# A change to a kernel

A Trainium2 kernel in raw Bass. Each change is traced through the code before it is run; then its result is given, and at the end why.

## The inputs

From the reference program:

~~~python
D_MODEL = 1024
BATCH = 1
SEQ = 256
DEPTH = 2
GRID_W = 64
MEM_LEN = 256
HEAD_DIM = 64
DA_HEADS = 4
DA_VDIM = 2 * HEAD_DIM
DA_QK = DA_HEADS * 2 * HEAD_DIM
DA_V = DA_HEADS * DA_VDIM
Q_BLOCK = 128
NA_HEADS = 8
NA_W = NA_HEADS * HEAD_DIM
NA_WIN_ROWS = 8
NA_WIN_COLS = 16
NA_QCOLS = 16
NA_KCOLS = 32
SC_W = 512
SC_K = 3
N_BRANCH = 3
BRANCH_W = 512
IN_SPLITS = (DA_QK, DA_QK, DA_V, NA_W, NA_W, NA_W, SC_W, SC_W, SC_W, N_BRANCH * D_MODEL)
IN_COLS = 7680
XA_HEADS = 4
XA_DIM = D_MODEL // XA_HEADS
D_FF = 2816
FFN_K = 3
ROPE_THETA = 10000.0
LN_EPS = 1e-5
D_MIX = D_MODEL
GLA_HEADS = 4
GLA_DK = 64
GLA_DV = 128
GLA_QK = GLA_HEADS * GLA_DK
GLA_WIDTH = GLA_HEADS * GLA_DV
GLA_LOWRANK = 16
GLA_TAU = 16.0
GLA_CHUNK = 64
SSD_HEADS = 8
SSD_HEADDIM = 64
SSD_WIDTH = SSD_HEADS * SSD_HEADDIM
SSD_GROUPS = 2
SSD_STATE = 64
SSD_BC = SSD_GROUPS * SSD_STATE
SSD_CONV = 4
SSD_CONV_DIM = SSD_WIDTH + 2 * SSD_BC
SSD_CHUNK = 128
D_FF_2 = 3584
N_EXPERTS = 8
TOP_K = 2
EPS = 1e-6
def setup_inputs(seed=0):
    out = dict(first_inputs(seed))
    for name, value in second_inputs(seed + 1).items():
        if name != "x":
            out[name + "_2"] = value
    return out
def setup_inputs(seed=0):
    import zlib
    import numpy as np
    out = dict(_drawn_inputs(seed))
    spreads = {}
    factors = {'lam_q1': 3.766,
     'lam_q2': 4.191,
     'lam_k2': 5.825,
     'subln_g': 8.0,
     'rpb': 8.0,
     'ffn_conv_b': 7.385,
     'norm1_w_2': 3.745,
     'gla_a_b_2': 5.076,
     'gla_norm_w_2': 8.0,
     'conv_b_2': 6.269,
     'ssd_norm_w_2': 26.762,
     'norm2_w_2': 3.473,
     'final_norm_w_2': 23.072,
     'd_skip_2': 30.057}
    for name, (base, spread) in spreads.items():
        noise = np.random.default_rng([zlib.crc32(name.encode()), seed]).standard_normal(out[name].shape)
        drawn = base * np.exp(spread * noise) if base else spread * noise
        out[name] = __import__('jax').numpy.asarray(drawn.astype(out[name].dtype))
    for name, factor in factors.items():
        out[name] = (out[name] * factor).astype(out[name].dtype)
    return out
~~~

## The kernel

This version passes the check below. Parts that the changes do not touch are left out, as marked.

~~~python
import math
from contextlib import ExitStack, contextmanager
import numpy as np
import concourse.bass as bass
from concourse import mybir
F32 = mybir.dt.float32
F32R = mybir.dt.float32r
ALU = mybir.AluOpType
ACT = mybir.ActivationFunctionType
AX = mybir.AxisListType
P = 128
TOK = 256
D = 1024
KD = D // P
DEPTH = 2
ALPHA = (2.0 * DEPTH) ** 0.25
SLOTS = 9
CH = 2048
CW = CH // KD
FF1, FF2 = 2816, 3584
# ... lines 21 to 23 left out
WK = CH // EC
# ... lines 25 to 30 left out
FIRST = {(kind, s): 2 * n for n, (kind, s) in enumerate(EXPERT_PARTS)}
# ... lines 32 to 38 left out
    def __init__(self, eng, own, given=()):
        self.eng, self.own, self.last = eng, own, own
        self.here, self.followed = {s.name: 1 for s in given}, set()
    def now(self, sem):
        return self.here.get(sem.name, 0)
    def bump(self, sem, by=1):
        self.followed.add(sem.name)
        self.here[sem.name] = self.here.get(sem.name, 0) + by
    def next(self, sem, by=1):
        self.bump(sem, by)
        return self.now(sem)
    def count(self, sem):
        self.last = sem if sem is not None else self.own
        self.bump(self.last)
        return self.last
# ... lines 54 to 67 left out
A_LNG, A_LNB, A_SUB, A_SCW, A_FF, A_LAM0, A_LAM1, A_LAMV = 0, 24, 48, 49, 61, 149, 150, 151
A_ALL = A_LAMV + 256
B_N1, B_N2, B_ADA, B_AB, B_GN, B_CW, B_CB, B_DTB, B_ALOG, B_DS, B_SN = 0, 8, 16, 64, 66, 67, 91, 97, 105, 113, 117
B_ALL = B_SN + 4
# ... lines 72 to 104 stand in the diff
BAD = []
def program(nc, io):
    w_in, w_branch, w_mix, xa_q, xa_kv, xa_o, ffn_in, ffn_out = (
        io[n] for n in ("w_in", "w_branch", "w_mix_out", "xa_q", "xa_kv", "xa_o", "ffn_w_in", "ffn_w_out"))
    with ExitStack() as ctx:
# ... lines 110 to 113 left out
        def sem(name):
            return ctx.enter_context(nc.semaphore(name))
        def tiles(ap, k):
            return ap.rearrange("p (k t) -> p k t", k=k)
# ... lines 118 to 122 left out
        xT = sb("xT", KD, TOK)
        work = sb("work", 2 * CH)
        yT = tiles(work[:, 0:CH], KD)
        merged = tiles(work[:, CH:2 * CH], KD)
        bias = work[:, 0:3072].rearrange("p (h j c) -> p h j c", h=8, j=6)
# ... lines 128 to 132 left out
        kb = sb("kb", 4, TOK)
        gates = sb("gates", 24, TOK)
        flat = gates[:, :, :].rearrange("p n t -> p (n t)")
# ... lines 136 to 142 left out
        par = sb("par", A_ALL)
        par2 = [par[:, l * B_ALL:(l + 1) * B_ALL] for l in range(DEPTH)]
        std = sb("std", TOK)
# ... lines 146 to 151 left out
        mods = sb("mods", DEPTH, 48)
# ... lines 153 to 197 left out
        ident = const[:, C_ID:C_ID + P]
# ... lines 199 to 201 left out
        eps1, eps2, one = (const[:, c:c + 1] for c in (C_EPS1, C_EPS2, C_ONE))
        banks = ctx.enter_context(nc.psum_tensor("bank", [P, 8, 512], F32))
        bank = [banks[:, b, :] for b in range(8)]
# ... lines 205 to 217 left out
        seg = flat[:, CH:2 * CH].rearrange("p (c h t) -> p c h t", c=2, h=8)
# ... lines 219 to 224 stand in the diff
        esilu, eact = flat[:, 0:EC], flat[:, 1024:1024 + EC]
        both = tiles(bank[6], ETILES)
        slots = const[:, C_IOTA:C_IOTA + P]
        w_loaded = [sem(f"w_loaded{s}") for s in range(6)]
        w_used = [sem(f"w_used{s}") for s in range(6)]
        bank_full = [sem(f"bank_full{b}") for b in range(8)]
        bank_free = [sem(f"bank_free{b}") for b in range(8)]
# ... lines 232 to 241 stand in the diff
        heads_ready, merged_ready, lam_dot, lam_exp = sem("heads_ready"), sem("merged_ready"), sem("lam_dot"), sem("lam_exp")
        sub_squares, sub_std, gates_ready = sem("sub_squares"), sem("sub_std"), sem("gates_ready")
# ... lines 244 to 251 left out
        down_done, x_hi_ready, x_lo_ready = sem("down_done"), sem("x_hi_ready"), sem("x_lo_ready")
# ... lines 253 to 268 left out
        chunk_hi, chunk_lo, chunk_done, src_ready, src_hi, src_lo = (
            sem(n) for n in ("chunk_hi", "chunk_lo", "chunk_done", "src_ready", "src_hi", "src_lo"))
# ... lines 271 to 317 left out
        def _(sp):
# ... lines 319 to 342 left out
            for l in range(DEPTH):
                with f.trip(LAYERS[l]):
                    parts = [(w_in[l], c) for c in range(6)]
# ... lines 346 to 352 stand in the diff
                        if (l, i) == (0, 1):
# ... lines 354 to 390 left out
        def _(pool):
# ... lines 392 to 396 left out
            pool.wait_ge(x_hi_ready, 1)
            pool.dma_start(memT[:, :, :], kpn(io["memT"])).then_inc(mem_in, 16)
            for l in range(DEPTH):
                src = io["rpb"][l].rearrange("h j i -> (h j i)")
# ... lines 401 to 407 stand in the diff
                w, c = io["ada_w_2"][n // 24], n % 24
                pool.dma_start(tiles(ring_tail[:, n % 3, :], KD), kpn(w)[:, :, c * CW:(c + 1) * CW]).then_inc(ada_loaded[n % 3], 16)
            for l in range(DEPTH):
                with f.trip(LAYERS[l]):
# ... lines 412 to 414 left out
                    pool.dma_start(par[:, :], io["par1"][l]).then_inc(par_in, 16)
                    for side in range(2):
                        for h in range(8):
                            at = io["windows"][l, :, h, 1 - side:7 - side, 63:127]
# ... lines 419 to 426 stand in the diff
            f.bump(x_ready)
            for l in range(DEPTH):
# ... lines 429 to 436 left out
        def _(pe):
# ... lines 438 to 448 left out
            def piece(t, pieces, ready):
                if t == 6:
                    pe.wait_ge(ready, f.next(ready))
                elif t % 2 == 0:
                    pe.wait_ge(pieces, f.next(pieces))
# ... lines 454 to 477 left out
            def three_normed(b, i, mixer=False):
                def before(p, t, j):
                    ready = (x_hi_ready, x_lo_ready, None)[p]
                    if ready is not None and t % 2 == 0 and j == 0:
                        pe.wait_ge(ready, pieces_of(ready))
                three(b, i, xs, order=passes(range(KD), (0,)) + passes(range(6), (2,)) + passes(range(KD), (1,)) + passes((6, 7), (2,)),
                      before=before, mixer=mixer)
# ... lines 485 to 498 left out
            def modulation(at, folds, first, full=False):
                for n in folds:
                    for j in range(2):
                        ins = nc.tensor.matmul(bank[at][:, 2 * (n - first) + j:2 * (n - first) + j + 1], fold(n)[:, j * P:(j + 1) * P], one,
                                               start=True, stop=True)
                if full:
                    ins.then_inc(mods_full, 1)
            def taken(b):
                pe.wait_ge(bank_free[b], f.now(bank_free[b]))
            def mean_piece(q, at=5):
                for t in (2 * q, 2 * q + 1):
                    mm(bank[at][:, 0:TOK], ones[:, :], yT[:, t, :], t == 0, t == KD - 1,
                       mean_ready if t == KD - 1 else None)
            def var_piece(q, at=4):
# ... lines 513 to 518 stand in the diff
            def norm_var(at=4, idle=(5, 8), rest=None):
                idle_products(idle[0])
                for q in range(4):
                    var_piece(q, at)
                if rest is not None:
                    rest()
                idle_products(idle[1])
            def turn_probs(u, n):
                pe.wait_ge(probs_ready, f.next(probs_ready))
                b = 4 + u % 2
                open_bank(b)
# ... lines 530 to 599 left out
            for l in range(DEPTH):
                with f.trip(LAYERS[l]):
# ... lines 602 to 661 left out
                    def late(sem, value, t0):
                        def before(p, t, j):
                            if (p, t, j) == (0, t0, 0):
                                pe.wait_ge(sem, value)
# ... lines 666 to 686 stand in the diff
                        for m in range(2):
# ... lines 688 to 701 left out
                                       probsT[:, n % 2, m, t, :], t == 0, t == 1, bank_full[b] if j and t else None)
# ... lines 703 to 708 stand in the diff
                    turn_probs(1, 4)
                    taken(3)
# ... lines 711 to 723 left out
                    for n in range(4):
                        if n == 0:
# ... lines 726 to 748 stand in the diff
                    norm_var()
                else:
                    modulation(3, range(29, 33), 24)
                    norm_var(0, (0, 8), lambda: modulation(3, range(33, 36), 24, True))
                    pe.wait_ge(mods_taken, DEPTH + 2)
                three_normed(0, 0, mixer=True)
# ... lines 755 to 912 left out
                else:
                    pe.wait_ge(router_in, 16)
# ... lines 915 to 921 stand in the diff
# ... lines 922 to 1040 left out
        def _(dve):
# ... lines 1042 to 1046 left out
            def take(b, dst, src=None):
                dve.wait_ge(bank_full[b], f.next(bank_full[b]))
                v.tensor_copy(dst, pairs(b) if src is None else src).then_inc(f.count(bank_free[b]), 1)
            def norm_centre(at=5):
                dve.wait_ge(mean_ready, f.next(mean_ready))
                for q in range(4):
                    y = yT[:, 2 * q:2 * q + 2, :]
                    v.tensor_tensor(y, y, spread(bank[at][:, 0:TOK], 2), ALU.subtract).then_inc(f.count(centred), 1)
            def low_part(l, i):
                n, at = (4 if 30 <= i < 42 else 8) * CW, SLOT_OF[i % 4]
                dve.wait_ge(chunk_hi, CHUNKS * l + i + 1)
                v.tensor_tensor(ring_low[:, at, 0:n], ring(at)[:, 0:n], highs[i % 3][:, 0:n].bitcast(F32), ALU.subtract).then_inc(chunk_lo, 1)
# ... lines 1059 to 1063 left out
            def normed(src, gains, biases=None, halves=(x_hi, x_lo), covered=None):
                hi, lo = halves
                dve.wait_ge(std_ready, f.next(std_ready))
                v.reciprocal(std[:, :], std[:, :]).then_inc(f.count(inv_ready), 1)
                if covered is not None:
                    covered()
                dve.wait_ge(inv_ready, f.now(inv_ready))
                for k in range(KD):
                    v.scalar_tensor_tensor(yT[:, k, :], src[:, k, :], gains[:, k:k + 1], std[:, :],
                                           ALU.mult, ALU.mult).then_inc(f.count(scaled if k % 2 else vector_step), 1)
                for q in range(4 if biases is not None else 0):
                    dve.wait_ge(x_hi_ready, f.next(x_hi_ready))
# ... lines 1076 to 1081 stand in the diff
                v.tensor_copy(mods[:, l, at:at + width], bank[b][:, column:column + width]).then_inc(mods_taken, 1)
# ... lines 1083 to 1118 left out
            def split_low(which, i, n, order=None):
                dve.wait_ge(ffn_hi, ffn_base[which] + (i if order is None else order) + 1)
                if i == 3 * n - 1:
                    dve.wait_ge(ffn_done, ffn_base[which] + i + 2 - DEPTH_HI)
                v.tensor_tensor(ffn_low(i, n), ring(ffn_slot(i, n)), w_hi[:, i % DEPTH_HI, :].bitcast(F32), ALU.subtract).then_inc(ffn_lo, 1)
# ... lines 1124 to 1135 left out
            norm_centre()
            low_part(0, 0)
# ... lines 1138 to 1143 stand in the diff
                        dve.wait_ge(par_in, f.next(par_in, 16))
                        lv = par[:, A_LAMV:A_LAMV + 256].rearrange("p (a b d) -> p a b d", a=2, b=2)
# ... lines 1146 to 1234 left out
                    for n in range(4):
                        for br in range(3):
# ... lines 1237 to 1244 left out
                            if br:
                                dve.wait_ge(f.last, f.now(f.last))
                                m = merged[:, 2 * n:2 * n + 2, :]
                                v.tensor_tensor(m, m, dst, ALU.add).then_inc(f.count(src_ready if br == 2 else vector_step), 1)
                            if br == 0 and n:
                                mix_low(n - 1)
# ... lines 1251 to 1279 stand in the diff
                    take(2, ka[:, 0:2, :])
                    low_part(l, 55)
# ... lines 1282 to 1290 left out
                    for h in range(4):
                        b, part = 2 + h % 2, slice(2 * h, 2 * h + 2)
                        f.bump(bank_full[b])
                        dve.wait_ge(src_hi, 12 * l + 9 + h)
# ... lines 1295 to 1311 stand in the diff
                        dve.wait_ge(gate_full[p], f.next(gate_full[p]))
# ... lines 1313 to 1317 left out
                        for j in range(2):
                            v.scalar_tensor_tensor(conva[:, p, j, 1:TOK], g[:, j, 0:TOK - 1], ffp[:, 4 * j:4 * j + 1],
                                                   conva[:, p, j, 1:TOK], ALU.mult, ALU.add).then_inc(f.count(vector_step), 1)
                        dve.wait_ge(f.last, f.now(f.last))
                        for j in range(2):
# ... lines 1323 to 1329 stand in the diff
                        else:
                            mixer_low(0, i)
# ... lines 1332 to 1348 stand in the diff
            def add_gated(l, which, n, b, done):
# ... lines 1350 to 1668 left out
        def _(eng):
            f = Follow(eng, scalar_step, free)
            a = nc.scalar
            def take(b, dst, src=None):
                eng.wait_ge(bank_full[b], f.next(bank_full[b]))
                a.copy(dst, tiles(bank[b][:, :], 2) if src is None else src).then_inc(f.count(bank_free[b]), 1)
# ... lines 1675 to 1681 left out
            def high_part(l, i):
                n, at = (4 if 30 <= i < 42 else 8) * CW, SLOT_OF[i % 4]
                loads[at] += 16
                eng.wait_ge(w_loaded[at], loads[at])
                if i >= 3:
                    eng.wait_ge(chunk_done, CHUNKS * l + i - 2)
                elif l:
                    eng.wait_ge(*((folded, 12 * l), (down_done, 10 * l + 1), (ffn_summed, 4 * l - 3))[i])
                a.copy(highs[i % 3][:, 0:n], ring(at)[:, 0:n]).then_inc(chunk_hi, 1)
# ... lines 1691 to 1701 left out
            def kept(biases):
                for k in range(KD):
                    ins = a.activation(xT[:, k, :], yT[:, k, :], ACT.Identity, bias=biases[:, k:k + 1])
                ins.then_inc(f.count(x_ready), 1)
            def norm(eps, src, before, each=True, at=4, covered=(None, None), more=False, same=False, between=()):
# ... lines 1707 to 1717 left out
                eng.wait_ge(var_ready, f.next(var_ready))
                a.activation(std[:, :], bank[at][:, 0:TOK], ACT.Sqrt, bias=eps).then_inc(f.count(std_ready), 1)
                if covered[1] is not None:
# ... lines 1721 to 1726 stand in the diff
                    for k in (2 * q, 2 * q + 1):
                        ins = a.activation(dst[:, k, :], yT[:, k, :], ACT.Identity, bias=biases[:, k:k + 1])
                    ins.then_inc(f.count(done if q == 3 else pieces), 1)
# ... lines 1730 to 1765 left out
            norm(eps1, yT, centred, covered=(lambda: high_part(0, 1), None))
# ... lines 1767 to 1772 stand in the diff
                    f.bump(bank_free[4])
# ... lines 1774 to 1822 left out
                    for c in range(12):
# ... lines 1824 to 1828 left out
                        if c in (2, 5, 8):
# ... lines 1830 to 1845 stand in the diff
# ... lines 1846 to 1866 left out
# ... lines 1867 to 1875 stand in the diff
                    dense(l, silu_conv, FF1 // CW, 12 * l, 12)
                    for i in range(3):
                        if l + 1 < DEPTH:
# ... lines 1879 to 1890 stand in the diff
            f.bump(x_ready, -1)
            for l in range(DEPTH):
# ... lines 1893 to 1979 left out
                else:
                    def high(e, c, done):
                        if done > 0:
# ... lines 1983 to 1989 stand in the diff
                    a.activation(pair[:, 0:2], pair[:, 0:2], ACT.Exp).then_inc(f.count(pair_exp), 1)
# ... lines 1991 to 2003 left out
                    def outputs():
                        for n in range(2):
                            a.copy(ye_hi[:, n * 512:(n + 1) * 512], bank[4 + n]).then_inc(ye_ready, 1)
# ... lines 2007 to 2045 left out
                    with eng.If(eng.value_load(crowded[0:1, 0:1], min_val=0, max_val=1) > 0):
# ... lines 2047 to 2053 stand in the diff
    for m in range(P):
# ... lines 2055 to 2113 left out
        for at, value in ((B_N1, columns(np.asarray(i["norm1_w_2"])[l])), (B_N2, columns(np.asarray(i["norm2_w_2"])[l])),
                          (B_ADA, columns(np.asarray(i["ada_b_2"])[l])), (B_AB, columns(np.asarray(i["gla_a_b_2"])[l])),
                          (B_GN, columns(np.asarray(i["gla_norm_w_2"])[l])), (B_CW, columns(np.asarray(i["conv_w_2"])[l])),
                          (B_CB, columns(np.asarray(i["conv_b_2"])[l])), (B_DTB, rows(np.asarray(i["dt_bias_2"])[l])),
                          (B_ALOG, rows(np.asarray(i["a_log_2"])[l])),
                          (B_DS, columns(np.repeat(np.asarray(i["d_skip_2"])[l], 64))),
# ... lines 2120 to 2126 left out
def kernel(**inputs):
# ... lines 2128 to 2131 left out
    io = {n: nc.dram_tensor(f"in_{n}", a.shape, F32, kind="ExternalInput").ap() for n, a in arrays.items()}
    io["out"] = nc.dram_tensor("outT", (D, TOK), F32, kind="ExternalOutput").ap()
    io["windows"] = nc.dram_tensor("windows", (DEPTH, 64, 8, 7, 127), F32, kind="Internal").ap()
# ... lines 2135 to 2137 left out
~~~

## The check

Each version is built for the chip and then run in the instruction-level simulator with its race detector on. The run must end, and the outputs must be finite and agree with the reference within bounds. A version can fail by a data race, a semaphore race, a deadlock, NaN or inf, wrong values, a read of memory that it has not written, or a refusal by the build. The simulator fills memory that was never written with NaN and refuses most reads of bytes that still belong to an earlier tile.

## Change 1, to the kernel above

~~~diff
--- before.py
+++ after.py
@@ -72,33 +72,33 @@
 LAYER1 = {
     "act_hi_ready0": 6, "act_hi_ready1": 5, "act_ready0": 6, "act_ready1": 5, "ada_loaded0": 64, "ada_loaded1": 64,
     "ada_loaded2": 64, "ada_loaded3": 32, "ada_loaded4": 48, "ada_loaded5": 32, "ada_loaded6": 48, "ada_loaded7": 48,
-    "ada_loaded8": 48, "bank_free0": 20, "bank_free1": 19, "bank_free2": 15, "bank_free3": 15, "bank_free4": 12,
-    "bank_free5": 11, "bank_free6": 14, "bank_free7": 14, "bank_full0": 20, "bank_full1": 19, "bank_full2": 15,
-    "bank_full3": 15, "bank_full4": 12, "bank_full5": 11, "bank_full6": 14, "bank_full7": 14, "bias_in": 256,
-    "centred": 12, "conv_ready0": 6, "conv_ready1": 5, "down_done": 10, "exp_ready": 20, "ffn_loaded0": 96,
+    "ada_loaded8": 48, "bank_free0": 19, "bank_free1": 18, "bank_free2": 16, "bank_free3": 16, "bank_free4": 12,
+    "bank_free5": 11, "bank_free6": 14, "bank_free7": 14, "bank_full0": 19, "bank_full1": 18, "bank_full2": 16,
+    "bank_full3": 16, "bank_full4": 12, "bank_full5": 11, "bank_full6": 14, "bank_full7": 14, "bias_in": 256,
+    "conv_ready0": 6, "conv_ready1": 5, "down_done": 10, "exp_ready": 20, "ffn_loaded0": 96,
     "ffn_loaded1": 96, "ffn_loaded2": 96, "ffn_loaded3": 80, "ffn_loaded4": 80, "ffn_loaded5": 80, "ffn_summed": 4,
     "fold_step": 0, "folded": 12, "gate_full0": 6, "gate_full1": 5, "gates_ready": 12, "heads_ready": 1,
-    "inv_ready": 3, "lam_dot": 1, "lam_exp": 1, "mean_ready": 3, "mixer_in": 2,
+    "inv_ready": 3, "lam_dot": 1, "lam_exp": 1, "mixer_in": 2,
     "mod_ready": 24, "mod_scaled": 24, "par_in": 16, "peak_ready": 20, "probs_ready": 20, "product_ready0": 6,
-    "product_ready1": 5, "scalar_step": 2, "scaled": 12, "silu_ready0": 6, "silu_ready1": 5,
-    "squares_ready": 12, "src_ready": 5, "std_ready": 3, "sub_squares": 1, "sub_std": 1, "summed": 4, "up_full0": 6,
-    "up_full1": 5, "var_ready": 3, "vector_step": 164, "w_loaded0": 240, "w_loaded1": 240, "w_loaded3": 256,
+    "product_ready1": 5, "scalar_step": 2, "silu_ready0": 6, "silu_ready1": 5,
+    "src_ready": 5, "std_ready": 3, "y_turned": 12, "x_turned": 12, "xn_first": 6, "xn_second": 6, "sub_squares": 1, "sub_std": 1, "summed": 4, "x_half": 3, "up_full0": 6,
+    "up_full1": 5, "var_ready": 3, "vector_step": 182, "w_loaded0": 240, "w_loaded1": 240, "w_loaded3": 256,
     "w_loaded4": 256, "w_used0": 21, "w_used1": 21, "w_used2": 6, "w_used3": 21, "w_used4": 21, "w_used5": 5,
-    "x_hi_ready": 12, "x_lo_ready": 12, "x_pieces": 6, "x_ready": 3,}
+    "x_hi_ready": 12, "x_lo_ready": 12, "x_ready": 3,}
 LAYER1B = {
     "act_hi_ready0": 6, "act_hi_ready1": 5, "act_ready0": 6, "act_ready1": 5, "ada_loaded0": 64, "ada_loaded1": 64,
     "ada_loaded2": 64, "ada_loaded3": 32, "ada_loaded4": 48, "ada_loaded5": 32, "ada_loaded6": 48, "ada_loaded7": 48,
-    "ada_loaded8": 48, "bank_free0": 20, "bank_free1": 19, "bank_free2": 15, "bank_free3": 15, "bank_free4": 12,
-    "bank_free5": 11, "bank_free6": 14, "bank_free7": 14, "bank_full0": 20, "bank_full1": 19, "bank_full2": 15,
-    "bank_full3": 15, "bank_full4": 12, "bank_full5": 11, "bank_full6": 14, "bank_full7": 14, "bias_in": 256,
-    "centred": 12, "conv_ready0": 6, "conv_ready1": 5, "down_done": 10, "exp_ready": 20, "ffn_loaded0": 96,
+    "ada_loaded8": 48, "bank_free0": 19, "bank_free1": 18, "bank_free2": 16, "bank_free3": 16, "bank_free4": 12,
+    "bank_free5": 11, "bank_free6": 14, "bank_free7": 14, "bank_full0": 19, "bank_full1": 18, "bank_full2": 16,
+    "bank_full3": 16, "bank_full4": 12, "bank_full5": 11, "bank_full6": 14, "bank_full7": 14, "bias_in": 256,
+    "conv_ready0": 6, "conv_ready1": 5, "down_done": 10, "exp_ready": 20, "ffn_loaded0": 96,
     "ffn_loaded1": 96, "ffn_loaded2": 96, "ffn_loaded3": 80, "ffn_loaded4": 80, "ffn_loaded5": 80, "ffn_summed": 4,
     "fold_step": 0, "folded": 12, "gate_full0": 6, "gate_full1": 5, "gates_ready": 12, "heads_ready": 1,
-    "inv_ready": 3, "lam_dot": 1, "lam_exp": 1, "mean_ready": 3, "mixer_in": 2,
+    "inv_ready": 3, "lam_dot": 1, "lam_exp": 1, "mixer_in": 2,
     "mod_ready": 24, "mod_scaled": 24, "par_in": 16, "peak_ready": 20, "probs_ready": 20, "product_ready0": 6,
-    "product_ready1": 5, "scalar_step": 2, "scaled": 12, "silu_ready0": 6, "silu_ready1": 5,
-    "squares_ready": 12, "src_ready": 5, "std_ready": 3, "sub_squares": 1, "sub_std": 1, "summed": 4, "up_full0": 6,
-    "up_full1": 5, "var_ready": 3, "vector_step": 160, "w_loaded0": 240, "w_loaded1": 240, "w_loaded3": 256,
+    "product_ready1": 5, "scalar_step": 2, "silu_ready0": 6, "silu_ready1": 5,
+    "src_ready": 5, "std_ready": 3, "y_turned": 12, "x_turned": 12, "xn_first": 6, "xn_second": 6, "sub_squares": 1, "sub_std": 1, "summed": 4, "x_half": 2, "up_full0": 6,
+    "up_full1": 5, "var_ready": 3, "vector_step": 178, "w_loaded0": 240, "w_loaded1": 240, "w_loaded3": 256,
     "w_loaded4": 256, "w_used0": 21, "w_used1": 21, "w_used2": 6, "w_used3": 21, "w_used4": 21, "w_used5": 5,
     "x_hi_ready": 8, "x_lo_ready": 8, "x_pieces": 3, "x_ready": 3,}
 LAYERS = (LAYER1, LAYER1B)
@@ -219,6 +219,13 @@
         xw = kb[:, 0:2, :].rearrange("p k t -> p (k t)")
         dtraw, dtabs, dt, aexp, wtail = (small[:, c:c + n] for c, n in ((0, 16), (16, 16), (32, 16), (48, 8), (56, 8)))
         logit, best, placef, pair = small[:, 0:16], small[:, 16:32], small[:, 32:48], small[:, 48:56]
+        stats = std[:, 0:48].rearrange("p (j q s) -> p j q s", j=2, q=4)
+        moments = std[:, 48:52].rearrange("p (j c) -> p j c", j=2)
+        dev, rinv, shift = (std[:, c:c + 2] for c in (52, 54, 56))
+        xn = tiles(flat[:, 0:CH], 2)
+        mix_banks, xa_banks, ffn_banks = (((4, 5), (6, 7)), (4, 6, 5, 7)), (((4, 5), (6, 7)), (2, 3, 4, 5)), (((0, 1), (3, 4)), (5, 6, 7, 4))
+        def feature(k, out_of):
+            return bank[out_of[k // 2]][:, (k % 2) * TOK:(k % 2 + 1) * TOK]
         htok = work[:, CH:2 * CH].rearrange("p (t d) -> p t d", t=2)
         share = small[:, 57:58]
         select, weigh = (tiles(kb[:, i, :], 2) for i in range(2))
@@ -232,10 +239,11 @@
         tensor_step, vector_step, scalar_step, pool_step = (sem(n + "_step") for n in ("tensor", "vector", "scalar", "pool"))
         inputs_in, mem_in, par_in, bias_in, par2_in = (sem(n) for n in ("inputs_in", "mem_in", "par_in", "bias_in", "par2_in"))
         windows_out, const_in = sem("windows_out"), sem("const_in")
-        x_ready, y_ready, mean_ready, centred = sem("x_ready"), sem("y_ready"), sem("mean_ready"), sem("centred")
-        x_pieces, y_pieces = sem("x_pieces"), sem("y_pieces")
+        x_ready, mean_ready, centred = sem("x_ready"), sem("mean_ready"), sem("centred")
+        x_pieces = sem("x_pieces")
         squares_ready, var_ready, std_ready = sem("squares_ready"), sem("var_ready"), sem("std_ready")
         summed, added, inv_ready, scaled = (sem(n) for n in ("summed", "added", "inv_ready", "scaled"))
+        y_turned, x_turned, xn_first, xn_second, x_half = (sem(n) for n in ("y_turned", "x_turned", "xn_first", "xn_second", "x_half"))
         answer_ready = sem("answer_ready")
         mixer_in, peak_ready, exp_ready, probs_ready = (
             sem("mixer_in"), sem("peak_ready"), sem("exp_ready"), sem("probs_ready"))
@@ -346,7 +354,8 @@
                     for k in range(24):
                         parts.append((w_in[l], 6 + k if k < 12 else 18 + gate_rows(k) // 2))
                     parts += [(w_branch[l, b], n) for n in range(4) for b in (2, 0, 1)]
-                    parts += [(w_mix[l], n) for n in range(4)] + [(xa_kv[l], n) for n in range(4)] + [(xa_q[l], n) for n in range(4)]
+                    parts += [(w_mix[l], n) for n in range(4)]
+                    parts += [(w, n) for first in (0, 2) for w in (xa_kv[l], xa_q[l]) for n in (first, first + 1)]
                     parts += [(xa_kv[l], n) for n in range(4, 8)] + [(xa_o[l], n) for n in range(4)]
                     for i, (w, c) in enumerate(parts):
                         load(kpn(w)[:, :, c * CW:(c + 1) * CW], SLOT_OF[i % 4])
@@ -401,7 +410,6 @@
                 pool.dma_start(io["windows"][l].rearrange("c h j i -> c (h j i)"),
                                bass.AP(src.tensor, src.offset, [[0, 64], [1, 8 * 7 * 127]])).then_inc(windows_out, 16)
             pool.wait_ge(windows_out, 16 * DEPTH)
-            f.bump(mean_ready)
             def fetch(n, first):
                 if n >= first + 3:
                     pool.wait_ge(folded, n - 2)
@@ -419,8 +427,8 @@
                             src = bass.AP(at.tensor, at.offset, [[8 * 7 * 127 - 1, 64], [127, 6], [1, 64]])
                             pool.wait_ge(chunk_done, CHUNKS * l + 3 + (8 * side + h) * 10 // 16)
                             pool.dma_start(bias[64 * side:64 * side + 64, h], src).then_inc(bias_in, 16)
-                    pool.wait_ge(mean_ready, f.now(mean_ready) + 2)
-                    f.bump(mean_ready, 3)
+                    pool.wait_ge(y_turned, f.now(y_turned) + 8)
+                    f.bump(y_turned, 12)
                     for n in range(12 * l, 12 * l + 12):
                         fetch(n, 12 * l)
             pool.wait_ge(x_ready, f.now(x_ready) + 1)
@@ -513,6 +521,24 @@
                 pe.wait_ge(squares_ready, f.next(squares_ready))
                 for t in (2 * q, 2 * q + 1):
                     mm(bank[at][:, 0:TOK], ones[:, :], squares[:, t, :], t == 0, t == KD - 1, var_ready if t == KD - 1 else None)
+            def flipped(out, src, done=None):
+                ins = nc.tensor.transpose(out, src, ident)
+                if done is not None:
+                    ins.then_inc(f.count(done), 1)
+                elif spent:
+                    ins.then_inc(f.count(w_used[spent.pop()]), 1)
+            def piece_turned(q, into):
+                for j in range(2):
+                    for t in range(2):
+                        at = (q % 2) * TOK + t * P
+                        flipped(bank[into[j][q // 2]][:, at:at + P], yT[:, 2 * q + t, j * P:(j + 1) * P], y_turned if j and t else None)
+            def turned_back(out_of):
+                for h in range(2):
+                    pe.wait_ge(xn_first, f.next(xn_first))
+                    pe.wait_ge(xn_second, f.next(xn_second))
+                    for k in range(4 * h, 4 * h + 4):
+                        for j in range(2):
+                            flipped(feature(k, out_of)[:, j * P:(j + 1) * P], xn[:, j, k * P:(k + 1) * P], x_turned if k % 2 and j else None)
             def idle_products(n, b=7):
                 for _ in range(n):
                     nc.tensor.matmul(bank[b][:, :], zeros[:, 0:P], zeros[:, :], start=True, stop=True)
@@ -666,21 +692,26 @@
                         return before
                     pe.wait_ge(src_lo, 8 * l + 6)
                     three(0, 42, xs, order=passes(range(6)) + passes((6, 7)), before=late(src_lo, 8 * l + 7, 6))
+                    for b in range(4, 8):
+                        taken(b)
                     for n in range(1, 4):
                         three(n, 42 + n, xs)
+                        taken(n - 1)
+                        piece_turned(n - 1, mix_banks[0])
                     mem = (mem_hi, mem_lo)
+                    def last_piece(p, t, j):
+                        if (p, t, j) == (0, 4, 0):
+                            taken(3)
+                            piece_turned(3, mix_banks[0])
+                    def back_within(p, t, j):
+                        if (p, t, j) == (0, 4, 0):
+                            turned_back(mix_banks[1])
                     pe.wait_ge(src_lo, 8 * l + 8)
-                    three(0, 46, mem)
-                    taken(3)
-                    for q in range(4):
-                        mean_piece(q)
-                    three(1, 47, mem)
-                    for q in range(4):
-                        var_piece(q)
-                    three(2, 48, mem)
-                    three(3, 49, mem)
-                    three_normed(0, 50)
-                    three(1, 51, xs)
+                    three(2, 46, mem, before=last_piece)
+                    three(3, 47, mem, before=back_within)
+                    three_normed(0, 48)
+                    three(1, 49, xs)
+                    three(2, 50, mem)
                     def memory_scores(u):
                         b = u % 2
                         open_bank(b)
@@ -703,6 +734,7 @@
                     taken(1)
                     memory_scores(0)
                     memory_scores(1)
+                    three(3, 51, mem)
                     three(2, 52, xs)
                     turn_probs(0, 4)
                     three(3, 53, xs)
@@ -726,23 +758,32 @@
                             three(0, 58, xs, order=passes(range(4)) + passes(range(4, 8)), before=late(bank_free[3], values_in, 4))
                         else:
                             three(n, 58 + n, xs)
+                        if n == 1:
+                            for b in range(4, 8):
+                                taken(b)
                         if n:
                             taken(n - 1)
-                            mean_piece(n - 1)
+                            piece_turned(n - 1, xa_banks[0])
                     taken(3)
-                    mean_piece(3)
-                    norm_var()
+                    piece_turned(3, xa_banks[0])
+                    idle_products(7, 1)
+                    turned_back(xa_banks[1])
+                    idle_products(2, 1)
                     folds = range(12 * l, 12 * l + 12)
                     def first_columns():
                         pe.wait_ge(folded, 12 * (l + 1))
                         modulation(2, folds[0:5], 12 * l)
                     ffn(l, FF1 // CW, first_columns)
+                    f.bump(var_ready, 3)
                     modulation(2, folds[5:8], 12 * l)
                     for q in range(4):
                         pe.wait_ge(summed, f.next(summed))
-                        mean_piece(q, 3)
-                    modulation(2, folds[8:10], 12 * l)
-                    norm_var(idle=(0, 8), rest=lambda: modulation(2, folds[10:12], 12 * l, True))
+                        piece_turned(q, ffn_banks[0])
+                    modulation(2, folds[8:12], 12 * l, True)
+                    idle_products(3)
+                    turned_back(ffn_banks[1])
+                    if l + 1 < DEPTH:
+                        idle_products(2, 1)
             for l in range(DEPTH):
                 if l == 0:
                     pe.wait_ge(mods_taken, DEPTH)
@@ -915,7 +956,7 @@
                     w = router_w
                     open_bank(0)
                     for t in range(KD):
-                        piece(t, y_pieces, y_ready)
+                        piece(t, x_pieces, x_pieces)
                         for j in range(2):
                             mm(bank[0][:, 8 * j:8 * j + 8], yT[:, t, j * P:(j + 1) * P], w[:, t, :], (t, j) == (0, 0), t == KD - 1,
                                bank_full[0] if (j, t) == (1, KD - 1) else None, skip_group_check=True)
@@ -1076,6 +1117,40 @@
                     for k in (2 * q, 2 * q + 1):
                         v.scalar_tensor_tensor(lo[:, k, :], yT[:, k, :], biases[:, k:k + 1], hi[:, k, :].bitcast(F32),
                                                ALU.add, ALU.subtract).then_inc(f.count(x_lo_ready if k % 2 else vector_step), 1)
+            def piece_moments(q, into):
+                dve.wait_ge(y_turned, f.next(y_turned))
+                for j in range(2):
+                    src = bank[into[j][q // 2]][:, (q % 2) * TOK:(q % 2 + 1) * TOK]
+                    v.bn_stats(stats[:, j, q, :], src).then_inc(f.count(vector_step), 1)
+            def inverted():
+                dve.wait_ge(f.last, f.now(f.last))
+                for j in range(2):
+                    v.bn_aggr(moments[:, j, :], std[:, 24 * j:24 * j + 24]).then_inc(f.count(var_ready if j else vector_step), 1)
+                dve.wait_ge(std_ready, f.next(std_ready))
+                v.reciprocal(rinv, dev).then_inc(f.count(vector_step), 1)
+                dve.wait_ge(f.last, f.now(f.last))
+                v.scalar_tensor_tensor(shift, moments[:, :, 0], -1.0, rinv, ALU.mult, ALU.mult).then_inc(f.count(inv_ready), 1)
+            def first_normalised(into):
+                dve.wait_ge(inv_ready, f.now(inv_ready))
+                for h in range(2):
+                    v.tensor_scalar(xn[:, 0, 512 * h:512 * h + 512], bank[into[0][h]][:, :], rinv[:, 0:1], shift[:, 0:1],
+                                    ALU.mult, ALU.add).then_inc(f.count(xn_first), 1)
+            def lows(gains, biases, out_of, halves):
+                hi, lo = halves
+                for q in range(4):
+                    f.bump(x_turned)
+                    if q < 2:
+                        dve.wait_ge(x_turned, f.now(x_turned))
+                        for k in (2 * q, 2 * q + 1):
+                            v.tensor_scalar(xT[:, k, :], feature(k, out_of), gains[:, k:k + 1], biases[:, k:k + 1],
+                                            ALU.mult, ALU.add).then_inc(f.count(vector_step), 1)
+                        dve.wait_ge(f.last, f.now(f.last))
+                    else:
+                        kept_in = (x_half, x_ready)[q - 2]
+                        dve.wait_ge(kept_in, f.next(kept_in))
+                    dve.wait_ge(x_hi_ready, f.next(x_hi_ready))
+                    part = slice(2 * q, 2 * q + 2)
+                    v.tensor_tensor(lo[:, part, :], xT[:, part, :], hi[:, part, :].bitcast(F32), ALU.subtract).then_inc(f.count(x_lo_ready), 1)
             def mods_take(n, l, at, width, b):
                 column = at if l else 0
                 dve.wait_ge(mods_full, n)
@@ -1138,6 +1213,7 @@
             normed(yT, eln[:, 0:8], eln[:, 8:16], xs)
             low_part(0, 1)
             low_part(0, 2)
+            f.bump(x_ready)
             for l in range(DEPTH):
                 with f.trip(LAYERS[l]):
                     def mix_lambda():
@@ -1251,29 +1327,36 @@
                             if c == 11:
                                 mix_low(3)
                             low_part(l, 33 + c)
-                    dve.wait_ge(x_ready, 3 * l + 1)
+                    if l == 0:
+                        dve.wait_ge(x_ready, 1)
                     for n in range(4):
+                        if n:
+                            piece_moments(n - 1, mix_banks[0])
                         dve.wait_ge(bank_full[n], f.next(bank_full[n]))
                         residual(n, n, bank_free[n])
-                        low_part(l, 45 + n)
+                        if n < 3:
+                            low_part(l, 45 + n)
                         if n == 0:
                             dve.wait_ge(src_hi, 12 * l + 8)
                             v.tensor_tensor(mem_lo[:, :, :], memT[:, :, :], mem_hi[:, :, :].bitcast(F32), ALU.subtract).then_inc(src_lo, 1)
-                    take(0, qb[:, 0:2, :])
-                    norm_centre()
+                    piece_moments(3, mix_banks[0])
+                    inverted()
+                    first_normalised(mix_banks[0])
+                    low_part(l, 48)
+                    take(2, qb[:, 0:2, :])
+                    lows(par[:, A_LNG:A_LNG + 8], par[:, A_LNB:A_LNB + 8], mix_banks[1], xs)
                     low_part(l, 49)
-                    take(1, qb[:, 2:4, :])
-                    normed(yT, par[:, A_LNG:A_LNG + 8], par[:, A_LNB:A_LNB + 8], xs, lambda: low_part(l, 50))
+                    take(3, qb[:, 2:4, :])
+                    low_part(l, 50)
+                    take(0, qa[:, 0:2, :])
                     low_part(l, 51)
-                    for n in (2, 3):
-                        take(n, kb[:, 2 * (n % 2):2 * (n % 2) + 2, :])
+                    take(1, qa[:, 2:4, :])
                     low_part(l, 52)
-                    for n in range(2):
-                        take(n, qa[:, 2 * n:2 * n + 2, :])
-                        if n == 0:
-                            low_part(l, 53)
+                    take(2, kb[:, 0:2, :])
                     peaks(0, 1.0 / 16)
                     peaks(1, 1.0 / 16)
+                    low_part(l, 53)
+                    take(3, kb[:, 2:4, :])
                     normalise(0, False)
                     normalise(1, False)
                     low_part(l, 54)
@@ -1295,17 +1378,20 @@
                         v.tensor_tensor(xs[1][:, part, :], pairs(b), xs[0][:, part, :].bitcast(F32), ALU.subtract).then_inc(f.count(bank_free[b]), 1)
                         if h == 1:
                             low_part(l, 60)
-                    dve.wait_ge(x_ready, 3 * l + 2)
                     for n in range(4):
+                        if n:
+                            piece_moments(n - 1, xa_banks[0])
                         dve.wait_ge(bank_full[n], f.next(bank_full[n]))
                         residual(n, n, bank_free[n])
                         if n == 0:
                             low_part(l, 61)
                         if n == 2:
                             split_low(l, 0, FF1 // CW)
-                    norm_centre()
-                    split_low(l, 1, FF1 // CW)
-                    normed(yT, par[:, A_LNG + 8:A_LNG + 16], par[:, A_LNB + 8:A_LNB + 16])
+                            split_low(l, 1, FF1 // CW)
+                    piece_moments(3, xa_banks[0])
+                    inverted()
+                    first_normalised(xa_banks[0])
+                    lows(par[:, A_LNG + 8:A_LNG + 16], par[:, A_LNB + 8:A_LNB + 16], xa_banks[1], (x_hi, x_lo))
                     def form(p, i):
                         v.tensor_copy(ffp[:, :], par[:, bass.ds(i * 8 + A_FF, 8)]).then_inc(f.count(vector_step), 1)
                         dve.wait_ge(f.last, f.now(f.last))
@@ -1323,7 +1409,6 @@
                             v.scalar_tensor_tensor(conva[:, p, j, 0:TOK - 1], g[:, j, 1:TOK], ffp[:, 4 * j + 2:4 * j + 3],
                                                    conva[:, p, j, 0:TOK - 1], ALU.mult, ALU.add).then_inc(f.count(conv_ready[p] if j else vector_step), 1)
                     dense(l, form, FF1 // CW, 12 * l, 12)
-                    dve.wait_ge(x_ready, f.now(x_ready) + 3)
                     for i in range(2):
                         if l + 1 < DEPTH:
                             low_part(l + 1, i)
@@ -1332,17 +1417,19 @@
                     for n in range(4):
                         dve.wait_ge(ffn_summed, f.next(ffn_summed))
                         residual(n, 4 + n, summed)
+                        if n:
+                            piece_moments(n - 1, ffn_banks[0])
+                    piece_moments(3, ffn_banks[0])
+                    inverted()
+                    first_normalised(ffn_banks[0])
+                    mods_take(l + 1, 0, 24 * l, 24, 2)
                     if l + 1 < DEPTH:
+                        lows(par[:, A_LNG + 16:A_LNG + 24], par[:, A_LNB + 16:A_LNB + 24], ffn_banks[1], xs)
                         low_part(l + 1, 2)
                     else:
+                        f.bump(x_turned, 4)
+                        f.bump(x_ready)
                         mixer_low(0, 2)
-                    norm_centre(3)
-                    def behind_inverse():
-                        mods_take(l + 1, 0, 24 * l, 24, 2)
-                    if l + 1 < DEPTH:
-                        normed(yT, par[:, A_LNG + 16:A_LNG + 24], par[:, A_LNB + 16:A_LNB + 24], xs, behind_inverse)
-                    else:
-                        normed(yT, par[:, A_LNG + 16:A_LNG + 24], covered=behind_inverse)
             def rms_gain(l, which, done=None):
                 v.scalar_tensor_tensor(gain[:, :], mods[:, l, 24 * which + 8:24 * which + 16], 1.0,
                                        par2[l][:, 8 * which:8 * which + 8], ALU.add, ALU.mult).then_inc(f.count(done), 1)
@@ -1721,6 +1808,21 @@
                     covered[1]()
                 if not more:
                     a.preload_act_table(ACT.Silu if eps is eps2 else ACT.Exp)
+            def second_normalised(eps, into):
+                a.preload_act_table(ACT.Sqrt)
+                eng.wait_ge(var_ready, f.next(var_ready))
+                a.activation(dev, moments[:, :, 1], ACT.Sqrt, bias=eps).then_inc(f.count(std_ready), 1)
+                eng.wait_ge(inv_ready, f.next(inv_ready))
+                for h in range(2):
+                    a.activation(xn[:, 1, 512 * h:512 * h + 512], bank[into[1][h]][:, :], ACT.Identity, bias=shift[:, 1:2],
+                                 scale=rinv[:, 1:2]).then_inc(f.count(xn_second), 1)
+            def outputs(dst, gains, biases, out_of, pieces, done, qs=range(4), fresh=True):
+                for q in qs:
+                    if fresh:
+                        eng.wait_ge(x_turned, f.next(x_turned))
+                    for k in (2 * q, 2 * q + 1):
+                        ins = a.activation(dst[:, k, :], feature(k, out_of), ACT.Identity, bias=biases[:, k:k + 1], scale=gains[:, k:k + 1])
+                    ins.then_inc(f.count(done if q == 3 else pieces), 1)
             def biased(dst, biases, pieces, done):
                 for q in range(4):
                     eng.wait_ge(scaled, f.next(scaled))
@@ -1767,6 +1869,7 @@
             biased(xs[0], eln[:, 8:16], x_hi_ready, x_hi_ready)
             high_part(0, 2)
             kept(eln[:, 8:16])
+            f.bump(inv_ready)
             for l in range(DEPTH):
                 with f.trip(LAYERS[l]):
                     f.bump(bank_full[4])
@@ -1830,16 +1933,18 @@
                             mix_high(c // 3)
                     eng.wait_ge(mem_in, 16)
                     a.copy(mem_hi[:, :, :], memT[:, :, :]).then_inc(src_hi, 1)
-                    for i in range(45, 50):
+                    for i in range(45, 49):
                         high_part(l, i)
-                    norm(eps1, yT, centred, covered=(None, lambda: high_part(l, 50)))
-                    biased(xs[0], par[:, A_LNB:A_LNB + 8], x_hi_ready, x_hi_ready)
-                    high_part(l, 51)
-                    kept(par[:, A_LNB:A_LNB + 8])
-                    for i in (52, 53, 54):
+                    second_normalised(eps1, mix_banks[0])
+                    affine = par[:, A_LNG:A_LNG + 8], par[:, A_LNB:A_LNB + 8], mix_banks[1]
+                    outputs(xs[0], *affine, x_hi_ready, x_hi_ready)
+                    outputs(xT, *affine, x_half, x_ready, (2, 3), False)
+                    a.preload_act_table(ACT.Exp)
+                    for i in range(49, 54):
                         high_part(l, i)
                     exps(0)
                     exps(1)
+                    high_part(l, 54)
                     high_part(l, 55)
                     probs_out(0, 0, True)
                     high_part(l, 56)
@@ -1867,9 +1972,11 @@
                     high_part(l, 61)
                     split_high(l, 0, FF1 // CW)
                     split_high(l, 1, FF1 // CW)
-                    norm(eps1, yT, centred)
-                    biased(x_hi, par[:, A_LNB + 8:A_LNB + 16], x_hi_ready, x_hi_ready)
-                    kept(par[:, A_LNB + 8:A_LNB + 16])
+                    second_normalised(eps1, xa_banks[0])
+                    affine = par[:, A_LNG + 8:A_LNG + 16], par[:, A_LNB + 8:A_LNB + 16], xa_banks[1]
+                    outputs(x_hi, *affine, x_hi_ready, x_hi_ready)
+                    outputs(xT, *affine, x_half, x_ready, (2, 3), False)
+                    a.preload_act_table(ACT.Exp)
                     def silu_conv(p):
                         eng.wait_ge(conv_ready[p], f.next(conv_ready[p]))
                         a.activation(silu[:, p, :, :], conva[:, p, :, :], ACT.Silu).then_inc(f.count(silu_ready[p]), 1)
@@ -1879,12 +1986,14 @@
                             high_part(l + 1, i)
                         else:
                             mixer_high(0, i)
-                    norm(eps1, yT, centred, more=l + 1 == DEPTH)
+                    second_normalised(eps1, ffn_banks[0])
+                    affine = par[:, A_LNG + 16:A_LNG + 24], par[:, A_LNB + 16:A_LNB + 24], ffn_banks[1]
                     if l + 1 < DEPTH:
-                        biased(xs[0], par[:, A_LNB + 16:A_LNB + 24], x_hi_ready, x_hi_ready)
-                        kept(par[:, A_LNB + 16:A_LNB + 24])
+                        outputs(xs[0], *affine, x_hi_ready, x_hi_ready)
+                        outputs(xT, *affine, x_half, x_ready, (2, 3), False)
+                        a.preload_act_table(ACT.Exp)
                     else:
-                        biased(xT, par[:, A_LNB + 16:A_LNB + 24], x_pieces, x_ready)
+                        outputs(xT, *affine, x_pieces, x_ready)
             def silu_gate(p):
                 eng.wait_ge(gate_full[p], f.next(gate_full[p]))
                 a.activation(silu[:, p, :, :], tiles(bank[2 * p][:, :], 2), ACT.Silu).then_inc(f.count(silu_ready[p]), 1)
@@ -1983,7 +2092,7 @@
                             eng.wait_ge(part_done, done)
                         eng.wait_ge(ffn_loaded[c % 6], f.next(ffn_loaded[c % 6], 16))
                         a.copy(ew_hi[:, (e * len(PARTS) + c) % DEPTH_HI, :], ring(c % 6)).then_inc(f.count(part_hi), 1)
-                    biased(yT, mods[:, l, 24:32], y_pieces, y_ready)
+                    biased(yT, mods[:, l, 24:32], x_pieces, x_pieces)
                     high(0, 0, 0)
                     high(0, 1, 0)
                     eng.wait_ge(route_in, f.next(route_in))
@@ -2047,7 +2156,7 @@
                         experts(0)
                         last_norm(1)
     if BAD:
-        raise AssertionError("counts per trip differ from the tables")
+        raise AssertionError("counts per trip differ from the tables" + str([{k: (per.get(k), v) for k, v in w.items()} for per, w in BAD]))
 def constants():
     c = np.zeros((P, C_ALL), np.float32)
     c[:, C_ID:C_ID + P] = np.eye(P)
~~~

### Trace

1. Hunks in order.
   - Tables: the `bank_free/full` 0-3 counts shift by one. `y_turned`, `x_turned` 12, `xn_first`, `xn_second` 6, `x_half` 3/2 are new. `vector_step` rises by 18.
   - Views: `stats`, `moments`, `dev`, `rinv`, `shift` in `std[:, 0:58]`; `xn` in `flat[:, 0:CH]`; bank maps `mix_banks`, `xa_banks`, `ffn_banks`.
   - Semaphores: five are added; `y_ready` and `y_pieces` go.
   - SP: `xa_kv` and `xa_q` chunks 46-53 are reordered.
   - Pool: the wait on `mean_ready` becomes one on `y_turned`.
   - PE: `flipped`, `piece_turned`, `turned_back` replace the mean and variance matmuls in three norms; the router waits on `x_pieces`.
   - DVE: `piece_moments`, `inverted`, `first_normalised`, `lows`, with new orders for takes and low parts.
   - ScalarE: `second_normalised`, `outputs`, moved high parts. The last hunk extends an assertion message.

2. Counts per trip. `piece_turned` increments `y_turned` once for each q, so 4 per norm and 12 per trip. `turned_back` increments `x_turned` at k = 1, 3, 5, 7, also 12. On DVE a norm with `lows` adds 8 `bn_stats`, 1 `bn_aggr`, 1 reciprocal and 4 xT writes to `vector_step`, which is 14 against 8 before. Three give +18, so 164 becomes 182. In layer 1 the last norm gives 10 against 4, so 160 becomes 178. `x_half` is 3, then 2, since the last norm uses `x_pieces`. These match the tables.

3. Offsets before the loop. ScalarE needs `inv_ready` 2 at its first new norm, and `f.bump(inv_ready)` supplies the 1 of the embedding norm. DVE needs `x_ready` 2 there; `f.bump(x_ready)` plus `f.next` gives 2, then 3, 4, 5, 6, and the closing bump gives 7. Whether later DVE code relied on the old count of 6 stands in omitted lines.

4. Chunk order. The new list is kv0, kv1, q0, q1, kv2, kv3, q2, q3 at 46-53. The banks are 2, 3, 0, 1, 2, 3, 2, 3. The DVE takes go to `qb[0:2]`, `qb[2:4]`, `qa[0:2]`, `qa[2:4]`, `kb[0:2]`, `kb[2:4]`, which is the same content per buffer as before. Banks 0 and 1 lose one use each and banks 2 and 3 gain one, as tabled.

5. Can the mix norm deadlock? `last_piece` in chunk 46 needs residual 3, which needs bank 3 filled by chunk 45, whose low part DVE forms at n = 0. `turned_back` in chunk 47 needs both halves of `xn`. ScalarE reaches `second_normalised` after `high_part` 48, which waits for its own load and for chunk 45. DVE forms low parts 46 and 47 at n = 1 and 2, and 48 after `first_normalised`. Nothing there waits on chunk 47's end. `high_part` 53 waits for chunk 50, issued before the scores; `high_part` 54 waits for chunk 51, which depends on no probabilities. The chain runs.

6. Statistics. `stats` has 6 values for each of 4 groups per token half; `bn_aggr` takes 24 and gives mean and variance. `inverted` waits on `f.last`, the total of `vector_step`, before aggregating. The first aggregation is covered by the second `vector_step` wait, the other by `var_ready` and `std_ready`. The shift is −mean·rinv. The values agree with a layer norm.

7. Are the return banks free? Mix: h = 0 writes 4 and 6, whose readers signalled `xn_first` 1 and `xn_second` 1; h = 1 writes 5 and 7 after the second signals. Cross attention: 2 and 3 were taken by the residuals, and 4 and 5 are `into[0]`, both read by `xn_first` 2. FFN: 5 and 6 are freed by `summed`, and h = 1 writes 7 and 4 after `xn_second` 2. Each pair is ordered.

8. Bank use while moments are read, mix norm. Pieces 0 and 1 share banks 4 and 6. PE writes piece 1 after `taken(1)`, so after residual 1. On DVE `piece_moments(0)` stands before `residual(1, ...)`: `if n: piece_moments(n - 1, mix_banks[0])` comes first. The queue is strict FIFO, so the read precedes the release. The cross attention loop has the same order.

9. The same question for the FFN norm. DVE runs `dve.wait_ge(ffn_summed, ...)`, `residual(n, 4 + n, summed)`, and only then `if n: piece_moments(n - 1, ffn_banks[0])`. PE runs `pe.wait_ge(summed, f.next(summed))`, `piece_turned(q, ffn_banks[0])`.
   - q = 0: after the first `summed`, PE writes columns 0:256 of bank 0 (j = 0) and bank 3 (j = 1), then `y_turned`.
   - n = 1: DVE finishes residual 1, raising the second `summed`. It then starts `bn_stats` on bank 0 columns 0:256, then bank 3 columns 0:256.
   - q = 1: the second `summed` releases PE into columns 256:512 of bank 0, then of bank 3.
   
   Does any wait separate them? `piece_moments(0)` waits on piece 0's `y_turned` only, and PE waits on nothing that follows that read. Both are released by residual 1's end. All 128 partitions are involved. The columns are disjoint, but the PSUM page of the Trainium skill says a TensorE write and a VectorE read in one bank and quadrant collide even at disjoint columns, and must be guarded by bank.

10. Other q. Pieces 2 and 3 share banks 1 and 4; `piece_moments(2)` again follows residual 3, which releases piece 3. The q = 1 read of banks 0 and 3 meets writes to 1 and 4, which is harmless. The fault therefore arises twice per layer.

11. A second bank matter. In `lows` for q < 2, DVE reads `feature(k, out_of)` after the same `x_turned` on which ScalarE's `outputs` reads that bank. Nothing orders these two reads. The same page counts read against read as a collision too, though no bytes change there and a race detector may accept it.

12. Aliases. `xn` lies over the gates' first 2048 columns. Other views of `flat` are in omitted lines. For the router, `biased` gives 4 increments of `x_pieces` and `piece` takes 4; other phase-two uses are not printed.

13. Weighing. Arithmetic, counts and chunk order hold where printed. The read-read pairs come earlier but are the weaker case. The firm fault is the FFN norm's `piece_moments(n - 1)` behind `residual(n)`, which leaves a DVE read and PE transposes in one bank with nothing between them. The forecast is a bank conflict reported as a race. The remaining doubt is whether disjoint columns are let through.

Verdict before the run: it fails with a data race (chance of passing: 39 in 100).

### Result

The version failed with a data race.

~~~text
PsumBankConflict: PSUM bank conflict (core 0): Activation READ(bank) and the earlier DVE READ(bank) both use PSUM bank 4, partitions 0-31, and nothing orders them: the earlier instruction is DVE instruction #257 and engine Activation is only synchronized with DVE instructions through #252.
Prior Instruction I-26979 : DVE TensorScalarPtr out=[dt.float32@xT_set+256:[[2048, 128], [1, 256]]] in=[dt.float32@bank_set+2304:[[4096, 128], [1, 256]], dt.float32@par_set+1:[[407, 128], [1, 1]], dt.float32@par_set+25:[[407, 128], [1, 1]]] op0=AluOpType.mult reverse0=False op1=AluOpType.add reverse1=False apply_transpose=False is_tensor_scalar_addr=False is_scalar_tensor_tensor=False is_tensor_tensor_scan=False negate_second_output=False  update:S[vector_step]++1
Current Instruction I-32067 : ACT Activation wait:S[x_turned]>=1 out=[dt.float32r@xs_hi_set:[[2048, 128], [1, 256]]] in=[dt.float32@bank_set+2048:[[4096, 128], [1, 256]], dt.float32@par_set+24:[[407, 128], [1, 1]], dt.float32@par_set:[[407, 128], [1, 1]], 0] func=ActivationFunctionType.Identity 
~~~

## Trying a fix

Step 11: DVE #257, k = 1 of `lows`, and ScalarE's k = 0 `outputs` read bank 4. ScalarE must finish each piece first; `x_hi_ready` marks that. Step 9's FFN order also needs mending, and `norm_var()` writes bank 7 under the last `outputs`; PE needs `x_ready` 7.

~~~diff
--- before.py
+++ after.py
@@ -788,4 +788,5 @@
                 if l == 0:
                     pe.wait_ge(mods_taken, DEPTH)
+                    pe.wait_ge(x_ready, 3 * DEPTH + 1)
                     norm_var()
                 else:
@@ -1140,4 +1141,5 @@
                 for q in range(4):
                     f.bump(x_turned)
+                    dve.wait_ge(x_hi_ready, f.next(x_hi_ready))
                     if q < 2:
                         dve.wait_ge(x_turned, f.now(x_turned))
@@ -1149,5 +1151,4 @@
                         kept_in = (x_half, x_ready)[q - 2]
                         dve.wait_ge(kept_in, f.next(kept_in))
-                    dve.wait_ge(x_hi_ready, f.next(x_hi_ready))
                     part = slice(2 * q, 2 * q + 2)
                     v.tensor_tensor(lo[:, part, :], xT[:, part, :], hi[:, part, :].bitcast(F32), ALU.subtract).then_inc(f.count(x_lo_ready), 1)
@@ -1416,8 +1417,8 @@
                             mixer_low(0, i)
                     for n in range(4):
+                        if n:
+                            piece_moments(n - 1, ffn_banks[0])
                         dve.wait_ge(ffn_summed, f.next(ffn_summed))
                         residual(n, 4 + n, summed)
-                        if n:
-                            piece_moments(n - 1, ffn_banks[0])
                     piece_moments(3, ffn_banks[0])
                     inverted()
~~~

ScalarE raises `x_hi_ready` after both reads of a piece and then moves to another bank, so DVE follows it. The FFN moments precede the `summed` that releases the next piece into their bank. The seventh `x_ready` follows all of ScalarE's return-bank reads. No increment moves between trips, so the tables hold, and each new wait depends on work already issued. The omitted phase-two counts and aliases of `flat` remain the main risk. Chance of passing: 62 in 100.

The patched version passed the check.

The pass confirms that DVE's read behind `x_hi_ready` removes the reported conflict; the patched version was not run on a chip. The patch cures the fault and keeps the change. It gives up overlap of the two engines on one pair, and the idle products before the second phase's first `var_piece` now wait for `x_ready`. The kept `x_turned` wait is redundant. No run tested the FFN reorder or the `x_ready` wait alone, so neither is proven.

## Why change 1 failed

The PSUM page of the Trainium skill gives the rule: two engines on one bank and quadrant collide, reads against reads included. It measured ScalarE-read with VectorE-read raising the error on 20 of 20 executes, with mostly wrong data for the colliding readers, so on a chip this kernel could take wrong values wherever the two reads overlap. Before the change, `biased`, `kept` and `normed` took the values from `yT` in SBUF.

The trace in hindsight. The forecast was right, but step 13 rests it on another cause, the FFN norm. Step 11 names the real pair.

Step 13 is false in calling the read-read pairs "the weaker case": the PSUM page counts them as collisions like a write against a read, and such a pair is what was reported. Step 11 is false in "a race detector may accept it": it refused. Its "no bytes change there" hides that colliding readers mostly get wrong data by the PSUM page.

Step 9's second fault was not reported and not run alone. By the printed order it is real, and the patched version lacks it: `piece_moments(n - 1, ffn_banks[0])` now precedes `residual(n, 4 + n, summed)`.

The trace does not look at bank 7 after the last norm. There `norm_var()` starts with idle products in it, and its wait on `mods_taken` does not follow ScalarE's read of that bank. This too was neither reported nor run alone.

The recounts in steps 2 and 4 hold. Steps 3 and 12 left doubts on omitted lines.

To carry over. When a change lets ScalarE and VectorE both read a PSUM result, check that a wait orders the two reads where they use one bank and quadrant, even in different columns. The producer's semaphore orders each read after the write, but not the reads against each other, and they need an order as much as a read and a write do.
